# A change to a kernel

A Trainium2 kernel in raw Bass. Each change is traced through the code before it is run; then its result is given, and at the end why.

## The inputs

From the reference program:

~~~python
D_MODEL = 1024
BATCH = 1
SEQ = 1024
DEPTH = 2
DEC_BATCH = 8
DEC_SEQ = 8
PAST_LEN = 4096
PAGE_SIZE = 128
N_A = DEPTH // 2
N_B = DEPTH - N_A
CONV_W = 31
E_A = 2 * D_MODEL
HEAD_DIM = 64
N_HEADS = D_MODEL // HEAD_DIM
E_B = N_HEADS * HEAD_DIM
PLE_DIM = 256
Q_BLOCK = 128
F_BIAS_INIT = 3.0
EPS = 1e-6
kernel_name = 'yoco_conformer_fox_decode_step'
_drawn_inputs = setup_inputs
def setup_inputs(seed: int = 0) -> dict:
    key = jax.random.key(seed)
    ks = jax.random.split(key, 32)
    n_pages = PAST_LEN // PAGE_SIZE
    n_used = DEC_BATCH * n_pages
    n_pool = n_used + max(1, n_used // 4)
    f32 = jnp.float32
    def nrm(k, shape, scale):
        return jax.random.normal(k, shape, f32) * scale
    perm = jax.random.permutation(ks[0], n_pool)
    page_table = perm[:n_used].reshape(DEC_BATCH, n_pages).astype(jnp.int32)
    return {
        'x_prompt': nrm(ks[1], (BATCH, SEQ, D_MODEL), 1.0),
        'x_sample': nrm(ks[2], (DEC_BATCH, DEC_SEQ, D_MODEL), 1.0),
        'state_conv': nrm(ks[3], (N_A, DEC_BATCH, CONV_W - 1, E_A), 1.0),
        'cache_k': nrm(ks[4], (n_pool, PAGE_SIZE, N_HEADS, HEAD_DIM), 1.0),
        'cache_v': nrm(ks[5], (n_pool, PAGE_SIZE, N_HEADS, HEAD_DIM), 1.0),
        'cache_logf': jax.nn.log_sigmoid(F_BIAS_INIT + nrm(ks[6], (n_pool, PAGE_SIZE, N_HEADS), 1.0)),
        'page_table': page_table,
        'p_prompt': nrm(ks[7], (DEPTH, BATCH, SEQ, PLE_DIM), 1.0),
        'p_sample': nrm(ks[8], (DEPTH, DEC_BATCH, DEC_SEQ, PLE_DIM), 1.0),
        'a_norm': 1.0 + nrm(ks[9], (N_A, D_MODEL), 0.02),
        'a_w_in': nrm(ks[10], (N_A, D_MODEL, 3 * E_A), D_MODEL ** -0.5),
        'a_conv_w': nrm(ks[11], (N_A, CONV_W, E_A), CONV_W ** -0.5),
        'a_conv_b': nrm(ks[12], (N_A, E_A), 0.02),
        'a_ln_g': 1.0 + nrm(ks[13], (N_A, E_A), 0.02),
        'a_ln_b': nrm(ks[14], (N_A, E_A), 0.02),
        'a_w_out': nrm(ks[15], (N_A, E_A, D_MODEL), E_A ** -0.5),
        'kv_norm': 1.0 + nrm(ks[16], (D_MODEL,), 0.02),
        'kv_w': nrm(ks[17], (D_MODEL, 2 * E_B + N_HEADS), D_MODEL ** -0.5),
        'kv_k_norm': 1.0 + nrm(ks[18], (HEAD_DIM,), 0.02),
        'kv_f_bias': F_BIAS_INIT + nrm(ks[19], (N_HEADS,), 0.1),
        'b_norm': 1.0 + nrm(ks[20], (N_B, D_MODEL), 0.02),
        'b_w_q': nrm(ks[21], (N_B, D_MODEL, 2 * E_B), D_MODEL ** -0.5),
        'b_q_norm': 1.0 + nrm(ks[22], (N_B, HEAD_DIM), 0.02),
        'b_w_out': nrm(ks[23], (N_B, E_B, D_MODEL), E_B ** -0.5),
        'ple_w': nrm(ks[24], (DEPTH, PLE_DIM, D_MODEL), PLE_DIM ** -0.5),
        'ple_gate_w': nrm(ks[25], (DEPTH, D_MODEL, D_MODEL), D_MODEL ** -0.5),
    }
def setup_inputs(seed=0):
    import zlib
    import numpy as np
    out = dict(_drawn_inputs(seed))
    spreads = {}
    factors = {'cache_logf': 3.185,
     'a_conv_b': 4.768,
     'a_ln_g': 7.443,
     'a_ln_b': 8.0,
     'kv_norm': 2.84,
     'kv_k_norm': 2.833,
     'b_norm': 8.0,
     'b_q_norm': 8.0}
    for name, (base, spread) in spreads.items():
        noise = np.random.default_rng([zlib.crc32(name.encode()), seed]).standard_normal(out[name].shape)
        drawn = base * np.exp(spread * noise) if base else spread * noise
        out[name] = __import__('jax').numpy.asarray(drawn.astype(out[name].dtype))
    for name, factor in factors.items():
        out[name] = (out[name] * factor).astype(out[name].dtype)
    return out
~~~

## The kernel

This version passes the check below. Parts that the changes do not touch are left out, as marked.

~~~python
from contextlib import ExitStack
import concourse.bass as bass
from concourse import mybir
F32 = mybir.dt.float32
F32R = mybir.dt.float32r
BF16 = mybir.dt.bfloat16
I32 = mybir.dt.int32
ALU = mybir.AluOpType
ACT = mybir.ActivationFunctionType
AX_X = mybir.AxisListType.X
ds = bass.ds
P = 128
D = 1024
KD = D // P
SEQ = 1024
DB, DS = 8, 8
RS = DB * DS
# ... lines 18 to 23 left out
H, HD = 16, 64
PAIRS = H // 2
# ... lines 26 to 31 left out
NQ = SEQ // P
# ... lines 33 to 38 left out
U_CONV, U_OUT, U_PLE, U_K, U_V, U_F, U_Q, U_Z, U_TAIL = 0, 48, 64, 72, 80, 88, 89, 97, 105
# ... lines 40 to 42 left out
TILE = 4352
def atleast(eng, sem, value):
    if not isinstance(value, int) or value > 0:
        eng.wait_ge(sem, value)
def flat(ap):
    return ap.rearrange("p a n -> p (a n)")
def build(nc, xT, pT, wA, wO, wP, wB, wW, cw, est, cst, fcon, bcon, ck, cv, clf, ptab,
          yT, cpT, csT, kT, vR, lfT):
    zT = nc.dram_tensor("zT_scr", (NCH, P, R), F32, kind="Internal").ap()
    qT = nc.dram_tensor("qT_scr", (PAIRS, P, R), F32, kind="Internal").ap()
    gT = nc.dram_tensor("gT_scr", (PAIRS, P, R), F32, kind="Internal").ap()
    lfG = nc.dram_tensor("lfG_scr", (DB * H, PAST), F32, kind="Internal").ap()
# ... lines 55 to 60 stand in the diff
        class Map:
            def __init__(self, at):
                self.at = at
            def __call__(self, name, shape, dt=F32):
                n = 2 if dt == BF16 else 4
                for s in shape[1:]:
                    n *= s
                t = nc.alloc_sbuf_tensor_at(name, shape, dt, offset=self.at)
                self.at += (n + 31) // 32 * 32
                assert self.at <= sbuf_end, (name, self.at, sbuf_end)
                return t
        def sem(name):
            return ctx.enter_context(nc.semaphore(name))
        PS = ctx.enter_context(nc.psum_tensor("PS", [P, 8, 512], F32))
# ... lines 75 to 77 left out
        FCON = m("FCON", [P, 3, P])
        IDENT, ONES, BONES = FCON[:, 0, :], FCON[:, 1, :], FCON[:, 2, :]
# ... lines 80 to 89 left out
        HH = m("HH", [P, KD, R], F32R)
        HL = m("HL", [P, KD, R], F32R)
        at_c = m.at
        CC = m("CC", [P, NCH, R])
# ... lines 94 to 96 left out
        WL = [m(f"WL{s}", [P, SLOT], F32R) for s in range(2)]
# ... lines 98 to 130 left out
        KN = m("KN", [P, R])
# ... lines 132 to 134 left out
        PB = [m(f"PB{s}", [P, 3, 512], BF16) for s in range(2)]
        assert m.at <= at_r
# ... lines 137 to 142 stand in the diff
        SMP = [m(f"SMP{s}", [P, 1]) for s in range(2)]
        RIP = [m(f"RIP{s}", [P, 1]) for s in range(2)]
# ... lines 145 to 147 left out
        QD = m("QD", [P, PAIRS, 32])
        OE = m("OE", [P, 2 * HD])
        assert m.at <= at_h
        m = Map(at_h)
        KV = [m(f"KV{s}", [P, GP, D]) for s in range(4)]
        PP = [m("PP0", [P, SEQ])]
        m = Map(at_c)
        SC = m("SC", [P, PAST + P])
        PT = [m(f"PT{s}", [P, SEQ]) for s in range(2)]
        PP.append(m("PP1", [P, SEQ]))
        OD = m("OD", [P, 4 * HD])
        assert m.at <= at_c + 7 * TILE
        m = Map(at_c + 7 * TILE)
        CB = m("CB", [96, PAST + RS], BF16)
# ... lines 162 to 183 stand in the diff
        WOF.append(Map(at_c)("WOF7", [P, D]))
        YS = Map(at_c + 7 * TILE)("YS", [RS, D])
        ZSM = Map(at_c + 8 * TILE)("ZSM", [P, PAIRS, RS])
        s_con, s_pt = sem("con_in"), sem("ptab_in")
        s_xin = [sem(f"xin{k}") for k in range(KD)]
        s_raw = [sem(f"raw_in{s}") for s in range(2)]
        s_hi, s_lo, s_unit = sem("whi"), sem("wlo"), sem("unit_done")
        s_sq0, s_st0, s_sd0, s_rc0 = sem("sq0"), sem("stat0"), sem("sd0"), sem("rstd0")
        s_t0, s_hh, s_h = sem("h_f32"), sem("h_hi"), sem("h_lo")
        s_est = [sem(f"est_in{s}") for s in range(2)]
        s_pad, s_u, s_zst, s_cst = (sem(x) for x in ("pad", "u", "z_out", "state_out"))
        s_prod, s_add, s_tap, s_c, s_csum = (sem(x) for x in ("prod", "add", "tap", "conv", "csum"))
        s_slot, s_eva = sem("slot_mm"), sem("slot_copied")
        s_mmu, s_mu, s_xc, s_sq1, s_var, s_sd1, s_rc1 = (
            sem(x) for x in ("mu_mm", "mu", "xc", "sq1", "var_mm", "sd1", "rstd1"))
        s_sqp = sem("sq1_pairs")
        s_t1, s_y1, s_m, s_mh, s_ml = (sem(x) for x in ("lnx", "lny", "m_f32", "m_hi", "m_lo"))
        s_z1 = [sem(f"z_in{s}") for s in range(2)]
        s_x1in, s_x1 = sem("x_in2"), sem("x1")
        s_xh, s_xl, s_prin, s_ph, s_pl = (sem(x) for x in ("x_hi", "x_lo", "p_in", "p_hi", "p_lo"))
        s_gate, s_sgp, s_t2, s_x2, s_sq2, s_ss2, s_st2, s_sd2, s_rc2 = (
            sem(x) for x in ("gate_mm", "gate_sig", "ple_prod", "x2", "sq2", "sumsq2", "stat2", "sd2", "rstd2"))
        s_g, s_gh, s_gl = sem("hkv_f32"), sem("hkv_hi"), sem("hkv_lo")
        s_kc, s_sq3, s_n, s_rs, s_rc, s_kn, s_kst = (
            sem(x) for x in ("kvq_copy", "sq3", "norm_mm", "norm_sd", "norm_rstd", "normed", "kq_out"))
        s_tr, s_vr, s_vst, s_zc = (sem(x) for x in ("v_transposed", "v_rows", "v_out", "z_silu"))
        s_gst = [sem(f"g_out{s}") for s in range(2)]
# ... lines 211 to 217 stand in the diff
        s_s, s_mx, s_nm, s_p, s_ri, s_pn, s_trp, s_ev, s_pv, s_o, s_ou, s_po = (
            sem(x) for x in ("scores", "row_max", "neg_max", "exp", "rinv", "probs", "p_transposed", "pt",
                             "pv", "o", "out_mm", "out_added"))
        s_dd, s_qn, s_sc, s_dmx, s_gmx, s_gm, s_ex, s_td, s_dv, s_rd, s_ridn, s_od, s_oe, s_oe2, s_to, s_os = (
            sem(x) for x in ("pages_used", "new_scores", "sc_copied", "group_max", "dec_max", "dec_neg_max", "dec_exp",
                             "d_transposed", "ptd", "dec_sum", "dec_rinv", "dec_o", "dec_o_heads", "dec_o_dup",
                             "dec_o_t", "dec_o_done"))
        s_zsm = sem("silu_z_in")
        s_wof, s_oz, s_ys, s_yc, s_yt, s_y = (
            sem(x) for x in ("wof_in", "oz", "ys_mm", "ys", "ys_t", "x3"))
        s_zero, s_braw, s_m4, s_end = sem("zero"), sem("braw_in"), sem("m4_in"), sem("y_out")
        block = ctx.enter_context(nc.Block())
        def paired(eng, n, body):
            for i in (0, 1):
                body(i, i, 0)
            with eng.Fori(1, n // 2 - 1) as i:
                body(2 * i, 0, i)
                body(2 * i + 1, 1, i)
            for i in (n - 2, n - 1):
                body(i, i % 2, i // 2)
        def at(t, i):
            return t[i] if isinstance(i, int) else t[ds(i, 1)].rearrange("x a b -> (x a) b")
# ... lines 240 to 255 left out
        SLOT_BANK = ((0, 1, 2), (3, 4, 0), (1, 2, 3))
# ... lines 257 to 261 left out
        order = (0, 7, 1, 6, 2, 5, 3, 4)
# ... lines 263 to 267 left out
        def started(b):
            return not (isinstance(b, int) and b == 0)
# ... lines 270 to 277 left out
        def _(sp):
            def raw(u, src, s, n=KD * P):
                atleast(sp, s_lo, u - 1)
                sp.dma_start(RAW[s][:, 0:n], src).then_inc(s_raw[s], 16)
# ... lines 282 to 332 left out
            def ple_loads(l, u0):
                with sp.Fori(0, KD // 2) as i:
                    for s in range(2):
                        raw(u0 + 2 * i + s, at(wP[l], 2 * i + s), (u0 + s) % 2, SLOT)
            ple_loads(0, U_PLE)
            for u in range(U_K, U_K + 2):
                raw(u, wB[u - U_K], u % 2)
# ... lines 340 to 349 stand in the diff
                    for kk in range(GP):
                        page = sp.value_load(PTAB[0:1, ds(NPG * b + GP * (t % NG) + kk, 1)], min_val=0,
# ... lines 352 to 354 left out
                        sp.dma_start(KV[t % 4][:, kk, :], at(ck if t < NG else cv, page)).then_inc(s_kv[t % 4], 16)
# ... lines 356 to 358 left out
            sp.wait_ge(s_ou, 16 * DB - 15)
# ... lines 360 to 364 left out
        def group(pe, st, s, xh, xl, nk, ready=None, first=True, last=True, off=0, base=0):
            for k in range(nk):
# ... lines 367 to 369 left out
                for r, (a, b) in enumerate(RCH):
# ... lines 371 to 373 left out
                    mm = pe.matmul(out, WL[s][:, kk], xh[:, k, a:b], start=False, stop=last and k == nk - 1)
            return mm
        def colsum(pe, st, src, first=True, last=True, w=None):
            for r, (a, b) in enumerate(RCH):
                mm = pe.matmul(bank(st, r)[:, 0:b - a], ONES if w is None else w, src[:, a:b], start=first, stop=last)
            return mm
        @block.tensor
        def _(pe):
# ... lines 382 to 385 left out
            def chunk(n, s, i):
                first = isinstance(n, int) and n == 0
                for kind in range(3):
                    w = (s + kind) % 2
                    pe.wait_ge(s_lo, 3 * n + kind + 1)
                    for r, (a, b) in enumerate(RCH):
# ... lines 392 to 396 left out
                        for k in range(KD):
# ... lines 398 to 402 left out
                            mm = pe.matmul(out, WL[w][:, kk], HH[:, k, a:b], start=False, stop=k == KD - 1)
# ... lines 404 to 493 left out
            def att_step(b, par, bh):
                real = not (isinstance(b, int) and b == DB)
                for t in range(16 if real else 1):
                    if real and t > NG:
                        decode_transpose(b, t - NG)
                    if real:
                        scores(b, t, par, bh)
                    if started(b) or t > 0:
                        prompt_transpose(b, t)
                    if t == 0 and started(b):
                        prompt_pv(b - 1, NQ - 1)
                    if real and t < NG:
                        decode_scores(b, t)
                    if t == 0 and started(b):
                        pe.wait_ge(s_oe2, b)
                        pe.wait_ge(s_ev, evacs(b, -1))
                        pe.transpose(PS[:, 6, 0:P], OE[:], IDENT).then_inc(s_to, 1)
                    if real and t > NG:
                        decode_pv(b, t)
                    if started(b) and real:
                        out_product(b, t, par, bh)
                    if real and t >= 2 and t % 2 == 0:
                        prompt_pv(b, t // 2 - 1)
                    if real and t == NG - 1:
                        new_scores(b)
                    if real and t == NG:
                        pe.wait_ge(s_ex, 9 * b + 1)
                        atleast(pe, s_os, b)
                        pe.wait_ge(s_ev, evacs(b, t - 1))
                        pe.transpose(PS[:, 6, 0:P], SC[:, PAST:PAST + P], IDENT).then_inc(s_td, 1)
                        decode_transpose(b, 0)
                        decode_pv(b, t)
# ... lines 526 to 533 stand in the diff
                    out = PS[:, 2 * hl + c, :]
                    pe.matmul(out[:, 0:e - a], BCON[0:96, B_SP + P * hl:B_SP + P * hl + P], CP[par][:, a:e],
                              start=True, stop=False)
# ... lines 537 to 544 stand in the diff
                pe.wait_ge(s_pn, 16 * b + t)
                nb = order[tp // 2] + 1
                for c in range((nb + 3) // 4):
# ... lines 548 to 557 left out
                    for k in range(4 * c, min(nb, 4 * c + 4)):
                        mm = pe.transpose(PS[:, 5 + c, P * (k % 4):P * (k % 4) + P],
                                          PP[tp % 2][:, P * k:P * k + P], IDENT)
                    mm.then_inc(s_trp, 1)
            def decode_scores(b, t):
# ... lines 563 to 570 left out
                for x in range(2):
                    for j in range(4):
                        p = 2 * j + x
                        mm = pe.matmul(PS[32 * j:32 * j + 32, 4, :], QD[:, p, :], KV[t % 4][:, :, P * p:P * p + P],
                                       start=False, stop=x == 1)
                mm.then_inc(s_dd, 1)
            def new_scores(b):
                pe.wait_ge(s_sc, 9 * b + NG)
                out = PS[:, 4, 0:RS]
                pe.matmul(out, BCON[0:96, B_SD:B_SD + P], CB[:, PAST:PAST + RS], start=True, stop=False)
                mn = slice(B_MN + RS * b, B_MN + RS * b + RS) if isinstance(b, int) else ds(B_MN + RS * b, RS)
                pe.matmul(out, BCON[:, B_ID:B_ID + P], BCON[:, mn], start=False, stop=False)
                for x in range(2):
                    for j in range(4):
                        p = 2 * j + x
                        mm = pe.matmul(PS[32 * j:32 * j + 32, 4, 0:RS], QD[:, p, :], KNW[:, p, :],
# ... lines 587 to 601 stand in the diff
                pe.wait_ge(s_dv, 9 * b + j + 1)
                pe.wait_ge(s_ev, evacs(b, NG + j - (2 if j else 1)))
                for kk in range(GP):
                    mm = pe.transpose(PS[:, 6, P * kk:P * kk + P], SC[:, 512 * j + P * kk:512 * j + P * kk + P], IDENT)
                mm.then_inc(s_td, 1)
            def decode_pv(b, t):
# ... lines 608 to 612 left out
                for kk in range(GP):
                    for g in range(4):
                        mm = pe.matmul(PS[32 * g:32 * g + 32, 4, 0:4 * HD], PTD[j % 2][:, kk, 32 * g:32 * g + 32],
# ... lines 616 to 621 left out
                mm.then_inc(s_dd, 1)
            def prompt_pv(b, i):
# ... lines 624 to 627 left out
                for k in range(order[i] + 1):
                    for hl in range(2):
                        mm = pe.matmul(PS[HD * hl:HD * hl + HD, 7, 0:P], VP[:, k, HD * hl:HD * hl + HD],
                                       PT[hl][:, P * k:P * k + P], start=k == 0, stop=k == order[i])
                mm.then_inc(s_pv, 1)
# ... lines 633 to 635 left out
            pe.wait_ge(s_zc, PAIRS)
            steps(pe, att_step)
# ... lines 638 to 650 stand in the diff
                pe.wait_ge(s_wof, 16 * PAIRS)
                for c in range(2):
                    mm = pe.matmul(PS[0:RS, c, :], OS[:, p, :], WOF[p][:, 512 * c:512 * c + 512], start=p == 0,
                                   stop=p == PAIRS - 1)
            mm.then_inc(s_ys, 1)
            pe.wait_ge(s_yc, 1)
            for k in range(KD):
                mm = pe.transpose(PS[:, 2, RS * k:RS * k + RS], YS[:, P * k:P * k + P], FCON[0:RS, 0, 0:RS])
            mm.then_inc(s_yt, 1)
# ... lines 660 to 662 left out
        def _(act):
            def hi(u, half_u, s, n=KD * P, conv=False):
# ... lines 665 to 685 left out
            def sigmoid_b(n, s, fills, r):
# ... lines 687 to 689 left out
                for dst, x, y, dec in u_place(UX[s], r):
                    src = PS[:, SLOT_BANK[0][r], x:y]
# ... lines 692 to 816 left out
            def h_hi(base):
                for k in range(KD):
                    act.wait_ge(s_g, base + k + 1)
                    act.activation(GH[:, k, :], (KN, SQ3)[k % 2][:], ACT.Copy).then_inc(s_gh, 1)
# ... lines 821 to 825 left out
            def norm(p, keys=True):
                act.wait_ge(s_n, p + 1)
                atleast(act, s_kn, p)
                scale, eps = (1.0 / HD, C_EPS) if keys else (1.0, C_EPQ)
# ... lines 830 to 832 left out
                g.then_inc(s_rs, 1)
            def square3(p, s, copies):
# ... lines 835 to 843 stand in the diff
                square3(m, s, m + 1)
            def v_unit(m, s, i):
# ... lines 846 to 851 stand in the diff
                if isinstance(m, int) and m == 0:
                    norm(PAIRS - 1)
            def q_unit(m, s, i):
                hi_next(U_Q, s, i)
                if isinstance(m, int) and m < 2:
# ... lines 857 to 862 stand in the diff
                square3(PAIRS + m, s, 2 * PAIRS + m + 1)
            def z_unit(m, s, i):
                if not (isinstance(m, int) and m == PAIRS - 1):
# ... lines 866 to 871 stand in the diff
                for r, (a, b) in enumerate(RCH):
                    g = act.activation(KC[s][:, a:b], bank(1 - s, r)[:, 0:b - a], ACT.Silu)
# ... lines 874 to 891 left out
            def att_step(b, par, bh):
                real = not (isinstance(b, int) and b == DB)
                for t in range(16 if real else 1):
                    item, hl = order[t // 2], t % 2
                    if real and t > NG:
                        decode_keys_first(b, t)
                    if t == NG:
                        act.wait_ge(s_qn, b + 1)
                        act.activation(SC[:, PAST:PAST + RS], PS[:, 4, 0:RS], ACT.Copy).then_inc(s_sc, 1)
                    if started(b) or t > 0:
                        tp = (t - 1) % 16
                        bb = b if t else b - 1
                        n = P * (order[tp // 2] + 1)
                        atleast(act, s_pv, NQ * bb + tp // 2)
                        for c in range((n + 511) // 512):
                            a, e = 512 * c, min(n, 512 * c + 512)
                            act.wait_ge(s_trp, evacs(bb, tp, c))
                            act.activation(PT[tp % 2][:, a:e], PS[:, 5 + c, 0:e - a], ACT.Copy).then_inc(s_ev, 1)
                    if not real:
                        continue
                    n = P * (item + 1)
                    act.wait_ge(s_nm, 16 * b + t + 1)
                    atleast(act, s_trp, evacs(b, t - 2) if started(b) or t > 1 else 0)
                    act.activation(PP[hl][:, 0:n], PS[:, 2 * hl:2 * hl + 2, :].rearrange("p a n -> p (a n)")[:, 0:n],
                                   ACT.Exp, bias=NMX[hl][:], accum_out=SMP[hl][:]).then_inc(s_p, 1)
                    if t < NG:
                        if isinstance(b, int) and b == t == 0:
                            for s in range(2):
                                act.wait_ge(s_gst[s], 16 * PAIRS // 2)
                        act.wait_ge(s_dd, 16 * b + t + 1)
                        atleast(act, s_td, 9 * b)
                        act.activation(SC[:, 512 * t:512 * t + 512], PS[:, 4, :], ACT.Copy).then_inc(s_sc, 1)
                        continue
                    j = t - NG
                    if j == 0:
                        act.wait_ge(s_gm, b + 1)
                        atleast(act, s_rd, b)
                        dec_exp(NG)
                        dec_exp(0)
                        act.wait_ge(s_td, 9 * b + 1)
                        atleast(act, s_dd, 16 * b)
                        act.activation(PTN[:], PS[0:RS, 6, 0:P], ACT.Copy).then_inc(s_dv, 1)
                    if j < NG - 1:
                        dec_exp(j + 1)
                    if j == 0:
                        decode_keys_first(b, t)
# ... lines 938 to 962 left out
        def _(pool):
            def lo(u, s, n=KD * P):
# ... lines 965 to 989 left out
            def csum(n):
                pool.wait_ge(s_c, n + 1)
                pool.wait_ge(s_csum, n + 1)
                src = tile(CC, n)
# ... lines 994 to 1025 left out
            def p_lo(l):
                for j in range(2):
                    pool.wait_ge(s_ph, 2 * l + j + 1)
                    pool.tensor_tensor(PL[:, j, :], PR[:, j, :], PH[:, j, :].bitcast(F32),
                                       ALU.subtract).then_inc(s_pl, 1)
            def ple(l, u0):
# ... lines 1032 to 1038 left out
                        add2(m - 1)
                paired(pool, KD, unit)
            lo(U_PLE, 0, SLOT)
# ... lines 1042 to 1050 stand in the diff
                pool.dma_start(vR[0:SEQ, cols].rearrange("(c p) n -> p c n", p=P), VR[:, 0:SEQ // P, :]).then_inc(s_vst, 16)
                pool.dma_start(vR[SEQ:R, cols], VR[0:RS, SEQ // P, :]).then_inc(s_vst, 16)
            def store_g(m, s):
                pool.wait_ge(s_zc, m + 1)
                pool.dma_start(at(gT, m), KC[s][:]).then_inc(s_gst[s], 16)
            def store_past(c, s):
# ... lines 1057 to 1068 stand in the diff
                    for hl in range(2):
                        dst = QD[HD * hl:HD * hl + HD, :, :].rearrange("p (j x) n -> p j x n", x=2)[
                            :, :, x, 16 * x + DS * hl:16 * x + DS * hl + DS]
                        src = qT.rearrange("(j x) p n -> p j x n", x=2)[HD * hl:HD * hl + HD, :, x, cols]
                        pool.dma_start(dst, src).then_inc(s_qd, 16)
                hs = slice(H * b, H * b + H) if isinstance(b, int) else ds(H * b, H)
                for x in range(3):
                    pool.dma_start(CB[32 * x:32 * x + H, 0:PAST], cPa[x, hs, :]).then_inc(s_cb, 16)
            def row(t, i, a, e):
                return t[i, :, a:e] if isinstance(i, int) else t[ds(i, 1), :, a:e].rearrange("x a b -> (x a) b")
            def load_vz(b):
                cols = slice(P * b, P * b + P) if isinstance(b, int) else ds(P * b, P)
                pool.dma_start(VP[:], vR[0:SEQ, cols].rearrange("(c p) n -> p c n", p=P)).then_inc(s_vp, 16)
                pool.dma_start(ZP[:], row(gT, b, 0, SEQ)).then_inc(s_zp, 16)
            def pads():
                for s in range(2):
                    pool.wait_ge(s_pst[s], 64)
                for s in range(2):
                    pool.memset(CP[s][:], 0.0).then_inc(s_pad2, 1)
# ... lines 1088 to 1094 left out
                pool.tensor_copy(BCON[:], BRAW[:]).then_inc(s_bcon, 1)
            def new_kv():
                pool.wait_ge(s_vst, 32 * PAIRS)
# ... lines 1098 to 1147 stand in the diff
            paired(pool, PAIRS, k_unit)
            paired(pool, PAIRS, v_unit)
            lo(U_Q, U_Q % 2)
            store_v(PAIRS - 1)
            store_past(PAIRS - 1, 1)
            paired(pool, PAIRS, q_unit)
            paired(pool, PAIRS, z_unit)
            store_g(PAIRS - 1, 1)
# ... lines 1156 to 1162 stand in the diff
                    load_vz(b)
# ... lines 1164 to 1177 stand in the diff
            pool.wait_ge(s_od, DB)
            for p in range(PAIRS):
                pool.dma_start(WOF[p][:], wW[p]).then_inc(s_wof, 16)
            p_lo(1)
            pool.wait_ge(s_ys, 1)
            lo(U_TAIL, U_TAIL % 2, SLOT)
            ple(1, U_TAIL)
        @block.vector
        def _(dve):
# ... lines 1187 to 1256 left out
            for k in range(KD):
                dve.wait_ge(s_xh, k + 1)
                dve.tensor_tensor(XL[:, k, :], X2[:, k, :], XH[:, k, :].bitcast(F32), ALU.subtract).then_inc(s_xl, 1)
# ... lines 1260 to 1263 left out
            def h_split(base, gain):
                for k in range(KD + 1):
# ... lines 1266 to 1270 left out
                    if k > 0:
                        dve.wait_ge(s_gh, base + k)
                        dve.tensor_tensor(GL[:, k - 1, :], (KN, SQ3)[(k - 1) % 2][:], GH[:, k - 1, :].bitcast(F32),
                                          ALU.subtract).then_inc(s_gl, 1)
            def norm(p, s, gain):
                dve.wait_ge(s_rs, p + 1)
# ... lines 1277 to 1282 stand in the diff
                dve.wait_ge(s_tr, m + 1)
                if isinstance(m, int) and m == 0:
                    dve.wait_ge(s_kn, PAIRS)
                else:
                    dve.wait_ge(s_vst, 32 * m)
                for c in range(2):
                    dve.tensor_copy(VR[:, 4 * c:4 * c + 4, :], PS[:, c, :].rearrange("p (c n) -> p c n", n=P))
                dve.tensor_copy(VR[0:RS, SEQ // P, :], PS[0:RS, 2, 0:P]).then_inc(s_vr, 1)
# ... lines 1291 to 1293 left out
            def past_sums():
# ... lines 1295 to 1297 left out
                dve.tensor_tensor_scan(CUM[:, 1:], LFP[:], LFP[:], CUM[:, 0:1], ALU.add, ALU.bypass).then_inc(s_cum, 1)
                dve.wait_ge(s_cum, 2)
# ... lines 1300 to 1305 stand in the diff
                    dve.wait_ge(s_vres, 1 + 4 * c + 2 * x)
                    dve.tensor_scalar(PB[s][:, x, :], v, 1.0, None, ALU.mult).then_inc(s_pb if x == 2 else s_vres, 1)
                    if x < 2:
                        dve.wait_ge(s_vres, 2 + 4 * c + 2 * x)
                        dve.tensor_tensor(v, v, PB[s][:, x, :], ALU.subtract).then_inc(s_vres, 1)
# ... lines 1311 to 1320 left out
            dve.wait_ge(s_unit, U_K - U_OUT)
# ... lines 1322 to 1327 left out
            dve.wait_ge(s_kst, 16 * PAIRS)
# ... lines 1329 to 1341 left out
            dve.tensor_tensor(E, E, S, ALU.mult).then_inc(s_f, 1)
            dve.wait_ge(s_f, 4)
            dve.tensor_tensor(S, E, E, ALU.mult).then_inc(s_f, 1)
            dve.wait_ge(s_f, 5)
            dve.wait_ge(s_kst, 32 * PAIRS)
            dve.tensor_scalar(A, S, 1.0 / 15, 0.0, ALU.mult, ALU.add).then_inc(s_f, 1)
            for j, odd in enumerate((13, 11, 9, 7, 5, 3)):
                dve.wait_ge(s_f, 6 + j)
                dve.scalar_tensor_tensor(out=A, in0=A, scalar=1.0 / odd, in1=S, op0=ALU.add,
                                         op1=ALU.mult).then_inc(s_f, 1)
            dve.wait_ge(s_f, 12)
# ... lines 1353 to 1371 left out
            def att_step(b, par, bh):
                real = not (isinstance(b, int) and b == DB)
                for t in range(16 if real else 1):
                    item, hl = order[t // 2], t % 2
# ... lines 1376 to 1399 left out
                    if t == NG and real:
                        dve.wait_ge(s_sc, 9 * b + NG + 1)
                        dve.tensor_reduce(MXD[:, NG:NG + 1], SC[:, PAST:PAST + RS], AX_X, ALU.max).then_inc(s_dmx, 1)
# ... lines 1403 to 1407 left out
                    if real:
                        dve.wait_ge(s_p, 16 * b + t + 1)
                        atleast(dve, s_pn, 16 * b + t - 1)
                        dve.reciprocal(RIP[hl][:], SMP[hl][:]).then_inc(s_ri, 1)
                        dve.wait_ge(s_ri, 16 * b + t + 1)
                        dve.tensor_scalar(PP[hl][:, 0:n], PP[hl][:, 0:n], RIP[hl][:], None, ALU.mult).then_inc(s_pn, 1)
                    if t == 0 and started(b):
                        prompt_o(b - 1, NQ - 1, 1 - par)
                        dve.wait_ge(s_to, b)
                        cols = slice(DS * b - DS, DS * b) if isinstance(b, int) else ds(DS * b - DS, DS)
                        for x in range(2):
                            src = PS[HD * x:HD * x + HD, 6, 0:P].rearrange("p (j x q) -> p j x q", x=2, q=DS)[:, :, x, :]
# ... lines 1420 to 1426 stand in the diff
                        dve.tensor_tensor(x, PS[:, 5, :], x, ALU.add).then_inc(s_po, 1)
                    if not real:
                        continue
                    if t >= 2 and hl == 0:
                        prompt_o(b, t // 2 - 1, par)
# ... lines 1432 to 1435 left out
            def prompt_o(b, i, par):
                dve.wait_ge(s_pv, NQ * b + i + 1)
                if i == 0:
                    dve.wait_ge(s_zp, 16 * (b + 1))
                    if not (isinstance(b, int) and b < 2):
                        dve.wait_ge(s_ou, 16 * b - 16)
                c = slice(P * order[i], P * order[i] + P)
                dve.tensor_tensor(OP[par][:, c], PS[:, 7, 0:P], ZP[:, c], ALU.mult).then_inc(s_o, 1)
# ... lines 1444 to 1505 left out
    for part in range(3):
        bcon[32 * part + hq // DS, B_SD + hq] = 1
        for hl in range(2):
# ... lines 1509 to 1547 left out
~~~

## The check

Each version is built for the chip and then run in the instruction-level simulator with its race detector on. The run must end, and the outputs must be finite and agree with the reference within bounds. A version can fail by a data race, a semaphore race, a deadlock, NaN or inf, wrong values, a read of memory that it has not written, or a refusal by the build. The simulator fills memory that was never written with NaN and refuses most reads of bytes that still belong to an earlier tile.

## Change 1, to the kernel above

~~~diff
--- before.py
+++ after.py
@@ -55,6 +55,8 @@
     cPr = nc.dram_tensor("cPr_scr", (3, H, SEQ), BF16, kind="Internal").ap()
     cPa = nc.dram_tensor("cPa_scr", (3, DB * H, PAST), BF16, kind="Internal").ap()
     cNw = nc.dram_tensor("cNw_scr", (3, H, RS), BF16, kind="Internal").ap()
+    kX = nc.dram_tensor("kX_scr", (PAIRS, 2, P, SEQ), F32, kind="Internal").ap()
+    qX = nc.dram_tensor("qX_scr", (PAIRS, 2, P, SEQ), F32, kind="Internal").ap()
     with ExitStack() as ctx:
         sbuf_base = (nc.sbuf_base + 31) // 32 * 32
         sbuf_end = nc.sbuf_usable_end
@@ -137,6 +139,8 @@
         VR = Map(at_c + 3 * TILE)("VR", [P, R // P + 1, P])
         VRES = LFP
         FPB = Map(at_c + 3 * TILE)("FPB", [H, 3, R], BF16)
+        KNH = [Map(m.at - 2 * 3072)("KNH0", [P, SEQ], F32R)]
+        KNL = [Map(at_c + 6 * TILE)("KNL0", [P, SEQ], F32R)]
         m = Map(at_x + KD * R * 4)
         NMX = [m(f"NMX{s}", [P, 1]) for s in range(2)]
         MXP = [m(f"MXP{s}", [P, 1]) for s in range(2)]
@@ -162,22 +166,23 @@
         CP = [m(f"CP{s}", [96, SEQ], BF16) for s in range(2)]
         BCON = m("BCON", [P, B_BF], BF16)
         M4 = m("M4", [P, B_N - B_M4])
-        KNW = m("KNW", [P, PAIRS, RS])
         VNW = m("VNW", [RS, D])
         BRAW = Map(m.at)("BRAW", [P, B_BF])
-        KT = [m("KT0", [P, SEQ])]
-        QT = [m("QT0", [P, SEQ])]
-        VP = m("VP", [P, NQ, P])
+        KX = [m("KX0", [P, 2, SEQ], F32R)]
+        KNH.append(Map(m.at)("KNH1", [P, SEQ], F32R))
         ZP = m("ZP", [P, SEQ])
+        KNL.append(Map(m.at)("KNL1", [P, SEQ], F32R))
+        QI = [m(f"QI{s}", [P, 3, P], F32R) for s in range(4)]
         PTN = m("PTN", [RS, P])
         assert m.at <= at_r
         m = Map(at_r)
-        KT.append(m("KT1", [P, SEQ]))
-        QT.append(m("QT1", [P, SEQ]))
+        KX.append(m("KX1", [P, 2, SEQ], F32R))
         OP = [m(f"OP{s}", [P, SEQ]) for s in range(2)]
-        WOP = [m(f"WOP{s}", [P, D]) for s in range(2)]
+        WOP = m("WOP", [P, D])
         PTD = [m(f"PTD{s}", [P, GP, P]) for s in range(2)]
         OS = m("OS", [P, PAIRS, RS])
+        VP = m("VP", [P, NQ, P])
+        KNW = m("KNW", [P, PAIRS, RS])
         m = Map(at_c + 9 * TILE)
         WOF = [m(f"WOF{p}", [P, D]) for p in range(PAIRS - 1)]
         assert m.at <= at_r
@@ -211,7 +216,9 @@
         s_fl, s_f, s_fe, s_fst = (sem(x) for x in ("fl", "logf_step", "logf_exp", "logf_out"))
         s_lfg, s_lfp, s_cum, s_pb, s_vres = (sem(x) for x in ("past_logf_gathered", "past_logf_in", "past_cum", "past_parts", "past_residual"))
         s_pst = [sem(f"past_out{s}") for s in range(2)]
-        s_q, s_wo = [sem(f"kq_in{s}") for s in range(2)], [sem(f"wo_in{s}") for s in range(2)]
+        s_q, s_wo = [sem(f"keys_in{s}") for s in range(2)], [sem(f"wo_in{s}") for s in range(2)]
+        s_qi = [sem(f"queries_in{s}") for s in range(4)]
+        s_knh, s_knl, s_kx = sem("normed_hi"), sem("normed_lo"), sem("parts_out")
         s_kv = [sem(f"pages_in{s}") for s in range(4)]
         s_pad2, s_bcon, s_knw, s_qd, s_cb, s_vp, s_zp = (
             sem(x) for x in ("pads", "bias_con", "new_kv_in", "qd_in", "cb_in", "v_in", "z_in"))
@@ -340,10 +347,31 @@
             sp.wait_ge(s_lfg, 16 * NPG * DB)
             sp.wait_ge(s_sd2, 1)
             sp.dma_start(LFP[:], lfG).then_inc(s_lfp, 16)
-            with sp.Fori(1, 16) as i:
-                for s in range(2):
-                    raw(U_K + 2 * i + s, at(wB, 2 * i + s), s)
-            raw(U_TAIL - 1, wB[U_TAIL - 1 - U_K], 0)
+            def store_normed(p, dst):
+                sp.wait_ge(s_kn, p + 1)
+                sp.dma_start(dst, KN[:]).then_inc(s_kst, 16)
+            def store_key_parts(p):
+                sp.wait_ge(s_knh, p + 1)
+                sp.dma_start(kX[p, 0, 0:HD], KNH[0][0:HD, :].bitcast(F32)).then_inc(s_kx, 16)
+                sp.dma_start(kX[p, 1, HD:P], KNH[0][HD:P, :].bitcast(F32)).then_inc(s_kx, 16)
+                sp.wait_ge(s_knl, p + 1)
+                sp.dma_start(kX[p, 0, HD:P], KNL[0][0:HD, :].bitcast(F32)).then_inc(s_kx, 16)
+                sp.dma_start(kX[p, 1, 0:HD], KNL[0][HD:P, :].bitcast(F32)).then_inc(s_kx, 16)
+            def store_query_parts(p):
+                sp.wait_ge(s_knh, PAIRS + p + 1)
+                sp.dma_start(qX[p, 0], KNH[1][:].bitcast(F32)).then_inc(s_kx, 16)
+                sp.wait_ge(s_knl, PAIRS + p + 1)
+                sp.dma_start(qX[p, 1], KNL[1][:].bitcast(F32)).then_inc(s_kx, 16)
+            for u in range(U_K + 2, U_TAIL):
+                raw(u, wB[u - U_K], u % 2)
+                if U_K + 5 <= u < U_K + 5 + PAIRS:
+                    store_normed(u - U_K - 5, kT[u - U_K - 5])
+                if U_Q + 5 <= u < U_Q + 5 + PAIRS:
+                    store_normed(PAIRS + u - U_Q - 5, qT[u - U_Q - 5])
+                if U_K + 6 <= u < U_K + 6 + PAIRS:
+                    store_key_parts(u - U_K - 6)
+                if U_Q + 6 <= u < U_Q + 6 + PAIRS:
+                    store_query_parts(u - U_Q - 6)
             sp.wait_ge(s_unit, U_TAIL - U_OUT)
             def pages(b):
                 for t in range(16):
@@ -526,8 +554,11 @@
             def scores(b, t, par, bh):
                 item, hl = order[t // 2], t % 2
                 n = P * (item + 1)
+                queries = QI[t // 2 % 4]
                 if t == 0:
-                    pe.wait_ge(s_q[par], 80 * (bh + 1))
+                    pe.wait_ge(s_q[par], 64 * (bh + 1))
+                if hl == 0:
+                    pe.wait_ge(s_qi[t // 2 % 4], 96 * b + 48 * (t // 8 + 1))
                 atleast(pe, s_p, 16 * b + t - 1)
                 for c in range((n + 511) // 512):
                     a, e = 512 * c, min(n, 512 * c + 512)
@@ -537,8 +568,9 @@
                     if e == n:
                         pe.matmul(out[:, n - P - a:n - a], BCON[:, B_ID:B_ID + P], BCON[:, B_MD:B_MD + P],
                                   start=False, stop=False)
-                    mm = pe.matmul(out[:, 0:e - a], QT[par][HD * hl:HD * hl + HD, P * item:P * item + P],
-                                   KT[par][HD * hl:HD * hl + HD, a:e], start=False, stop=True)
+                    pe.matmul(out[:, 0:e - a], queries[:, hl, :], KX[par][:, hl, a:e], start=False, stop=False)
+                    mm = pe.matmul(out[:, 0:e - a], queries[HD * hl:HD * hl + HD, 2, :],
+                                   KX[par][HD * hl:HD * hl + HD, hl, a:e], start=False, stop=True)
                 mm.then_inc(s_s, 1)
             def prompt_transpose(b, t):
                 tp = (t - 1) % 16
@@ -587,15 +619,16 @@
                                        start=False, stop=x == 1)
                 mm.then_inc(s_qn, 1)
             def out_product(b, t, par, bh):
-                half, mo = t // 8, t % 8
+                half, mo = t % 2, t // 2
                 pe.wait_ge(s_ev, evacs(b, t - 1, 0))
                 atleast(pe, s_po, 16 * b - 16 + t)
+                if t % 8 == 0:
+                    pe.wait_ge(s_wo[t // 8], 16 * b)
                 if t == 0:
-                    pe.wait_ge(s_wo[1 - par], 16 * (bh + par))
                     pe.wait_ge(s_o, NQ * b - 1)
-                if t == 8:
+                if t == 1:
                     pe.wait_ge(s_o, NQ * b)
-                pe.matmul(PS[:, 5, :], WOP[1 - par][:, P * mo:P * mo + P],
+                pe.matmul(PS[:, 5, :], WOP[:, P * mo:P * mo + P],
                           OP[1 - par][:, 512 * half:512 * half + 512], start=True, stop=True).then_inc(s_ou, 1)
             def decode_transpose(b, j):
                 pe.wait_ge(s_ex, 9 * b + j + 2)
@@ -638,13 +671,16 @@
             for u in range(2 * KD):
                 if u == 0:
                     pe.wait_ge(s_o, NQ * DB)
-                    pe.wait_ge(s_wo[1], 16 * DB // 2)
+                    pe.wait_ge(s_wo[0], 16 * DB)
+                if u == KD:
+                    pe.wait_ge(s_wo[1], 16 * DB)
+                if u == 0:
                     pe.wait_ge(s_od, DB)
                     pe.wait_ge(s_os, DB)
                     pe.wait_ge(s_po, 16 * (DB - 1))
                 if u >= 4:
                     pe.wait_ge(s_po, 16 * (DB - 1) + u - 3)
-                pe.matmul(PS[:, 3 + u % 4, :], WOP[1][:, P * (u // 2):P * (u // 2) + P],
+                pe.matmul(PS[:, 3 + u % 4, :], WOP[:, P * (u // 2):P * (u // 2) + P],
                           OP[1][:, 512 * (u % 2):512 * (u % 2) + 512], start=True, stop=True).then_inc(s_ou, 1)
             pe.wait_ge(s_oz, 1)
             for p in range(PAIRS):
@@ -835,9 +871,19 @@
                 atleast(act, s_n, p)
                 act.wait_ge(s_kc, copies)
                 act.activation(SQ3[:], KC[s][:], ACT.Square).then_inc(s_sq3, 1)
+            def parts_hi(p, phase):
+                act.wait_ge(s_kn, p + 1)
+                if phase == 0:
+                    atleast(act, s_kx, 64 * p)
+                else:
+                    act.wait_ge(s_kx, 64 * PAIRS + 32 * (p - PAIRS))
+                atleast(act, s_knl, p)
+                act.activation(KNH[phase][:], KN[:, 0:SEQ], ACT.Copy).then_inc(s_knh, 1)
             def k_unit(m, s, i):
                 hi_next(U_K, s, i)
                 atleast(act, s_kn, m - 1)
+                if not (isinstance(m, int) and m < 2):
+                    parts_hi(m - 2, 0)
                 copy_out(U_K + m, s)
                 if not (isinstance(m, int) and m == 0):
                     norm(m - 1)
@@ -846,6 +892,7 @@
                 hi_next(U_V, s, i)
                 if isinstance(m, int) and m < 2:
                     act.wait_ge(s_kn, PAIRS - 1 + m)
+                    parts_hi(PAIRS - 2 + m, 0)
                 else:
                     act.wait_ge(s_tr, m - 1)
                 copy_out(U_V + m, s)
@@ -857,6 +904,7 @@
                     act.wait_ge(s_tr, PAIRS - 1 + m)
                 else:
                     act.wait_ge(s_kn, PAIRS + m - 1)
+                    parts_hi(PAIRS + m - 2, 1)
                 copy_out(U_Q + m, s)
                 if not (isinstance(m, int) and m == 0):
                     norm(PAIRS + m - 1, keys=False)
@@ -866,6 +914,7 @@
                     hi_next(U_Z, s, i)
                 if isinstance(m, int) and m < 2:
                     act.wait_ge(s_kn, 2 * PAIRS - 1 + m)
+                    parts_hi(2 * PAIRS - 2 + m, 1)
                 else:
                     act.wait_ge(s_gst[s], 16 * i)
                 act.wait_ge(s_unit, U_Z + m + 1 - U_OUT)
@@ -1042,9 +1091,6 @@
             p_lo(0)
             ple(0, U_PLE)
             add2(KD - 1)
-            def store_kn(p, dst):
-                pool.wait_ge(s_kn, p + 1)
-                pool.dma_start(dst, KN[:]).then_inc(s_kst, 16)
             def store_v(m):
                 cols = slice(m * P, m * P + P) if isinstance(m, int) else ds(m * P, P)
                 pool.wait_ge(s_vr, m + 1)
@@ -1057,12 +1103,23 @@
                 cols = slice(c * 512, c * 512 + 512) if isinstance(c, int) else ds(c * 512, 512)
                 pool.wait_ge(s_pb, c + 1)
                 pool.dma_start(cPa[:, :, cols].rearrange("x h n -> h x n"), PB[s][:]).then_inc(s_pst[s], 16)
-            def load_kq(b, par):
-                pool.dma_start(KT[par][:], row(kT, b, 0, SEQ)).then_inc(s_q[par], 16)
-                pool.dma_start(QT[par][:], row(qT, b, 0, SEQ)).then_inc(s_q[par], 16)
+            def load_keys(b, par):
+                src = kX[b] if isinstance(b, int) else kX[ds(b, 1)].rearrange("x h p n -> (x h) p n")
+                pool.dma_start(KX[par][:].bitcast(F32), src.rearrange("h p n -> p h n")).then_inc(s_q[par], 16)
+                load_bias(b, par)
+            def load_bias(b, par):
                 hs = slice(2 * b, 2 * b + 2) if isinstance(b, int) else ds(2 * b, 2)
                 for x in range(3):
                     pool.dma_start(CP[par][32 * x:32 * x + 2, :], cPr[x, hs, :]).then_inc(s_q[par], 16)
+            def load_queries(b, i):
+                cols = slice(P * order[i], P * order[i] + P)
+                hi, lo = [qX[b, x, :, cols] if isinstance(b, int) else
+                          qX[ds(b, 1), x, :, cols].rearrange("x p n -> (x p) n") for x in range(2)]
+                dst = QI[i % 4]
+                for half in range(2):
+                    pool.dma_start(dst[HD * half:HD * half + HD, 0:2, :].bitcast(F32),
+                                   hi.rearrange("(h d) n -> d h n", d=HD)).then_inc(s_qi[i % 4], 16)
+                pool.dma_start(dst[:, 2, :].bitcast(F32), lo).then_inc(s_qi[i % 4], 16)
             def load_qc(b):
                 cols = slice(SEQ + DS * b, SEQ + DS * b + DS) if isinstance(b, int) else ds(SEQ + DS * b, DS)
                 for x in range(2):
@@ -1098,50 +1155,57 @@
                 pool.dma_start(KNW[:], kT[:, :, SEQ:R].rearrange("a p n -> p a n")).then_inc(s_knw, 16)
                 pool.dma_start(VNW[:], vR[SEQ:R, :]).then_inc(s_knw, 16)
             def queries():
+                forget_out()
+                pool.wait_ge(s_fst, 48)
                 pool.wait_ge(s_kst, 32 * PAIRS)
                 pool.wait_ge(s_bcon, 1)
                 pool.wait_ge(s_pad2, 4)
-                pool.dma_start(KT[0][:], kT[0, :, 0:SEQ]).then_inc(s_q[0], 16)
-                pool.dma_start(QT[0][:], qT[0, :, 0:SEQ]).then_inc(s_q[0], 16)
+                pool.wait_ge(s_kx, 96 * PAIRS)
                 load_qc(0)
+                load_keys(0, 0)
+                for x in range(4):
+                    load_queries(0, x)
             def forget_out():
                 pool.wait_ge(s_f, F_STEPS)
                 pool.dma_start(lfT, FL[0:H, :]).then_inc(s_fst, 16)
                 pool.dma_start(cPr.rearrange("x h n -> h x n"), FPB[:, :, 0:SEQ]).then_inc(s_fst, 16)
                 pool.dma_start(cNw.rearrange("x h n -> h x n"), FPB[:, :, SEQ:R]).then_inc(s_fst, 16)
             def biases():
-                pool.wait_ge(s_fst, 48)
-                for x in range(3):
-                    pool.dma_start(CP[0][32 * x:32 * x + 2, :], cPr[x, 0:2, :]).then_inc(s_q[0], 16)
                 for x in range(3):
                     pool.dma_start(CB[32 * x:32 * x + H, PAST:PAST + RS], cNw[x]).then_inc(s_cb, 16)
-                pool.wait_ge(s_gst[0], 64)
-                load_vz(0)
             q_work = {0: pads, 1: pads_cb, 6: constants, 7: new_kv}
-            z_work = {1: queries, 6: forget_out, 7: biases}
+            z_work = {6: queries, 7: biases}
+            def parts_lo(p, phase):
+                pool.wait_ge(s_knh, p + 1)
+                if phase == 0:
+                    atleast(pool, s_kx, 64 * p)
+                else:
+                    pool.wait_ge(s_kx, 64 * PAIRS + 32 * (p - PAIRS))
+                pool.tensor_tensor(KNL[phase][:], KN[:, 0:SEQ], KNH[phase][:].bitcast(F32),
+                                   ALU.subtract).then_inc(s_knl, 1)
             def k_unit(m, s, i):
                 lo_next(U_K, s, i)
-                if not (isinstance(m, int) and m == 0):
-                    store_kn(m - 1, at(kT, m - 1))
+                if not (isinstance(m, int) and m < 2):
+                    parts_lo(m - 2, 0)
             def v_unit(m, s, i):
                 lo_next(U_V, s, i)
-                if isinstance(m, int) and m == 0:
-                    store_kn(PAIRS - 1, kT[PAIRS - 1])
-                else:
+                if isinstance(m, int) and m < 2:
+                    parts_lo(PAIRS - 2 + m, 0)
+                if not (isinstance(m, int) and m == 0):
                     store_v(m - 1)
                     store_past(m - 1, 1 - s)
             def q_unit(m, s, i):
                 lo_next(U_Q, s, i)
-                if not (isinstance(m, int) and m == 0):
-                    store_kn(PAIRS + m - 1, at(qT, m - 1))
+                if not (isinstance(m, int) and m < 2):
+                    parts_lo(PAIRS + m - 2, 1)
                 if isinstance(m, int) and m in q_work:
                     q_work[m]()
             def z_unit(m, s, i):
                 if not (isinstance(m, int) and m == PAIRS - 1):
                     lo_next(U_Z, s, i)
-                if isinstance(m, int) and m == 0:
-                    store_kn(2 * PAIRS - 1, qT[PAIRS - 1])
-                else:
+                if isinstance(m, int) and m < 2:
+                    parts_lo(2 * PAIRS - 2 + m, 1)
+                if not (isinstance(m, int) and m == 0):
                     store_g(m - 1, 1 - s)
                 if isinstance(m, int) and m in z_work:
                     z_work[m]()
@@ -1156,7 +1220,12 @@
             pool.wait_ge(s_unit, U_TAIL - U_OUT)
             for s in range(2):
                 pool.wait_ge(s_gst[s], 16 * PAIRS // 2)
+            load_vz(0)
             pool.memset(SC[:, PAST + RS:], 0.0).then_inc(s_pad2, 1)
+            def load_wo(b, part):
+                half = slice(4 * P * part, 4 * P * part + 4 * P)
+                src = wW[b, :, half] if isinstance(b, int) else wW[ds(b, 1), :, half].rearrange("x a n -> (x a) n")
+                pool.dma_start(WOP[:, half], src).then_inc(s_wo[part], 16)
             def att_step(b, par, bh):
                 if started(b):
                     pool.wait_ge(s_o, NQ * b)
@@ -1164,14 +1233,26 @@
                 last = isinstance(b, int) and b == DB - 1
                 if not last:
                     atleast(pool, s_s, 16 * b)
-                    load_kq(b + 1, 1 - par)
-                if started(b) and not (isinstance(b, int) and b == 1):
-                    pool.wait_ge(s_ou, 16 * b - 16)
-                pool.dma_start(WOP[par][:], at(wW, b)).then_inc(s_wo[par], 16)
+                    load_keys(b + 1, 1 - par)
+                if started(b):
+                    atleast(pool, s_ou, 16 * b - 16)
+                    load_wo(b - 1, 1)
+                for x in range(4, 8):
+                    pool.wait_ge(s_s, 16 * b + 2 * x - 6)
+                    load_queries(b, x)
+                if started(b):
+                    pool.wait_ge(s_ou, 16 * b - 8)
+                load_wo(b, 0)
                 if not last:
                     pool.wait_ge(s_qn, b + 1)
                     load_qc(b + 1)
-            paired(pool, DB, att_step)
+                    for x in range(4):
+                        pool.wait_ge(s_s, 16 * b + 2 * x + 10)
+                        load_queries(b + 1, x)
+            for b in range(DB):
+                att_step(b, b % 2, b // 2)
+            pool.wait_ge(s_ou, 16 * DB - 16)
+            load_wo(DB - 1, 1)
             pool.wait_ge(s_qn, DB)
             pool.dma_start(ZSM[:], gT[:, :, SEQ:R].rearrange("a p n -> p a n")).then_inc(s_zsm, 16)
             pool.wait_ge(s_o, NQ * DB)
@@ -1277,6 +1358,7 @@
                 dve.reciprocal(RS3[:], RS3[:]).then_inc(s_rc, 1)
                 dve.wait_ge(s_rc, p + 1)
                 atleast(dve, s_kst, 16 * p)
+                atleast(dve, s_knl, p)
                 dve.scalar_tensor_tensor(out=KN[:], in0=KC[s][:], scalar=CST[:, gain:gain + 1], in1=RS3[:],
                                          op0=ALU.mult, op1=ALU.mult).then_inc(s_kn, 1)
             def rows_first(m):
@@ -1300,6 +1382,8 @@
                 dve.tensor_scalar(VRES[:], CUM[:, 1:], CUM[:, PAST:], -1.0, ALU.subtract, ALU.mult).then_inc(s_vres, 1)
             def past_parts(c, s, i):
                 v = VRES[:, c * 512:(c + 1) * 512] if isinstance(c, int) else VRES[:, ds(c * 512, 512)]
+                if isinstance(c, int) and c == 0:
+                    dve.wait_ge(s_kx, 64 * PAIRS)
                 if not (isinstance(c, int) and c < 2):
                     dve.wait_ge(s_pst[s], 16 * i)
                 for x in range(3):
@@ -1420,7 +1504,7 @@
                             o = dve.tensor_copy(OS[HD * x:HD * x + HD, :, cols], src)
                         o.then_inc(s_os, 1)
                     if started(b) and real:
-                        half, mo = t // 8, t % 8
+                        half, mo = t % 2, t // 2
                         dve.wait_ge(s_ou, 16 * b - 16 + t + 1)
                         atleast(dve, s_po, 16 * b - 32 + t + 1 if not (isinstance(b, int) and b == 1) else 0)
                         x = X2[:, mo, 512 * half:512 * half + 512]
~~~

### Trace

**1. Hunks, in order.**
- DRAM: new `kX_scr` and `qX_scr`.
- SBUF: `KNH[0]` at `m.at - 2 * 3072`, the bytes of the two `PB` tiles. `KNL[0]` at `at_c + 6 * TILE`.
- SBUF: `KT`/`QT` become `KX`. `KNH1`, `ZP`, `KNL1` and `QI` share a region. `VP` and `KNW` move after `OS`; `WOP` becomes one tile.
- Semaphores: `s_qi`, `s_knh`, `s_knl`, `s_kx`.
- SP: the loop over units 74 to 104 is unrolled, and stores of normed tiles and of parts are mixed in.
- PE: `scores` uses hi/lo operands with new waits; `out_product` and the tail use the single `WOP`.
- ACT: `parts_hi` in the k, v, q and z units.
- Pool: `parts_lo`, `load_keys`, `load_queries`, `load_wo`; `queries`, `forget_out` and `load_vz(0)` move; `att_step` is unrolled.
- DVE: `norm` waits on `s_knl`; `past_parts(0)` waits on `s_kx`; `out_product`'s half/mo order changes.

**2. Space.** The first region removes `KNW` 2048, `KT0` 4096, `QT0` 4096 and `VP` 4096, 14336 bytes in all. It adds `KX0` 8192 and four `QI` of 1536, also 14336. Those balance. The `at_r` region loses 8192 (`KT1`, `QT1`) and 4096 (one `WOP`), and gains 8192, 4096 and 2048, a net 2048. The limit there depends on left-out lines, so that total cannot be formed.

**3. `KN` reuse.** Could DVE overwrite `KN` while ACT, Pool or the store still read it? `norm(p)` waits `s_kst >= 16 * p` and `s_knl >= p`. `parts_lo(p-1)` itself waits `s_knh >= p`, so the ACT read is done before that subtract. Three readers, two waits, and the third is implied: `atleast(dve, s_knl, p)` closes it.

**4. Key loop, a middle trip, p = 3.** SP at u = 80 issues `raw(80)`, which waits `s_lo >= 79`, that is `lo` of unit 78. It then waits `s_kn >= 4` for `store_normed(3)`. DVE's `norm(3)` needs `s_kst >= 48` (`store_normed(2)` at u = 79) and `s_knl >= 3` (Pool `parts_lo(2)` in `k_unit(4)`). `parts_hi(2)` needs `s_kx >= 128`, from `store_key_parts(0)` and `(1)` at u = 78 and 79. All of those lie earlier on SP, and `raw(79)` needs only `lo(77)`, from Pool's `k_unit(4)` ahead of `parts_lo(2)`. The middle of the key loop moves.

**5. Which unit `lo_next` splits.** Its body is left out, but callers fix it. After the v units Pool calls `lo(U_Q, U_Q % 2)`, unit 89, so `v_unit(7)` supplies 88 = `U_F`. The z units skip `lo_next` at m = 7, where the next unit would be 105 = `U_TAIL`, split explicitly later. So unit m of a phase splits base + m + 1. PE's `pe.wait_ge(s_lo, 3 * n + kind + 1)` shows the count is the unit number plus one. Hence `raw(u)`'s `atleast(sp, s_lo, u - 1)` means that unit u - 2 has been split.

**6. Last keys against the past sums.** `KNH[0]` lies on `PB`, hence the new line `dve.wait_ge(s_kx, 64 * PAIRS)` in `past_parts` at c = 0. Can 512 be reached in time? Each `store_key_parts` adds four increments of 16, so 512 needs p = 7. The guard `U_K + 6 <= u < U_K + 6 + PAIRS` puts p = 7 at u = 85, after `raw(85, ...)` in the same trip.
- `raw(85)` waits `s_lo >= 84`, that is `lo(83)`.
- Unit 83 is `U_V + 3`, split by Pool's `lo_next` in `v_unit(2)`.
- Before it, `v_unit(1)` runs `lo(82)`, `parts_lo(7, 0)`, `store_v(0)`, then `store_past(0, 0)`.
- `store_past(0)` executes `pool.wait_ge(s_pb, c + 1)`, `s_pb >= 1`.
- `s_pb` rises only at the end (x == 2) of `past_parts(0)`, which first waits `s_kx >= 512`.

The circle is SP `raw(85)` → Pool `v_unit(2)` → Pool `store_past(0)` → DVE `past_parts(0)` → SP `store_key_parts(7)`.

**7. Can another increment break the circle?** When SP stands at `raw(85)`, the parts stored are p = 0 to 6: u = 84 gives 84 - 78 = 6. `s_kx` is at most 7 * 64 = 448. Query parts also add to `s_kx`, but start at u = 89 + 6 = 95, later on the same SP queue. `s_lo` stands at 83 after `lo(82)`. The only printed splitter of weights is Pool's `lo`. Pool's instructions wait in program order, so `lo(83)` cannot pass the blocked `store_past(0)`. The Python test `isinstance(c, int) and c == 0` is met, because `paired` calls its first two bodies with plain integers. The DVE call site of `past_parts` is left out, but Pool's wait for `s_pb >= 1` needs that call wherever it stands. Nothing in the printed lines escapes the circle.

**8. Remaining places, briefly.** Query parts: p = 7 is at u = 102, whose `raw` needs `lo(100)`, from `z_unit(2)`. `queries` waits `s_kx >= 768` only in `z_unit(6)`, so that wait has room; the contrast with step 6 is that its consumer sits four units later. `WOP` first half: `load_wo(b, 0)` follows `s_ou >= 16 * b - 8`, after the eight products with mo 0 to 3 of the previous pair; the counts agree. `QI` slots: `load_queries(b, 4)` waits `s_s >= 16 * b + 2`, both heads of item 0 having been read; this closes. `KX` operands are F32R on both sides, contraction 128 then 64 with matching start partitions.

**9. Overlaps that cannot be decided.** Whether `KNL[0]` at `at_c + 6 * TILE` meets a live tile during the key phase depends on left-out allocations. No printed line shows a conflict, so the verdict does not rest on it.

**10. Weighing.** The cycle of step 6 is independent of schedule: `raw(85)` needs a split that Pool issues only after a chunk whose buffer is released by the store queued behind `raw(85)`. No race or wrong value before it is shown by the printed code. The run is expected to stop in the V phase, with SP on `s_lo`, Pool on `s_pb` and DVE on `s_kx`. The forecast is a deadlock.

Verdict before the run: it deadlocks (chance of passing: 4 in 100).

### Result

The version deadlocked.

~~~text
DeadlockException: Deadlock detected!
simulate(): machine quiescent with 43 timeline(s) still parked — deadlock:
  core 0 I-13543: parked on SemWait { wait: SyncWait { sync_type: semaphore, id: 114, ant_name: Some("unit_done"), wait_mode: sem_ge_reg, wait_value: None, wait_reg: Some("Activation_tmp_13540") }, receive_overhead_ns: 8 }
  core 0 I-15386: parked on SemWait { wait: SyncWait { sync_type: semaphore, id: 189, ant_name: Some("past_parts"), wait_mode: sem_ge_imm, wait_value: Some(1), wait_reg: None }, receive_overhead_ns: 8 }
  core 0 I-1656: parked on SemWait { wait: SyncWait { sync_type: semaphore, id: 113, ant_name: Some("wlo"), wait_mode: sem_ge_imm, wait_value: Some(84), wait_reg: None }, receive_overhead_ns: 0 }
  core 0 I-17212: parked on SemWait { wait: SyncWait { sync_type: semaphore, id: 203, ant_name: Some("parts_out"), wait_mode: sem_ge_imm, wait_value: Some(512), wait_reg: None }, receive_overhead_ns: 11 }
  core 0 I-7335: parked on SemWait { wait: SyncWait { sync_type: semaphore, id: 113, ant_name: Some("wlo"), wait_mode: sem_ge_reg, wait_value: None, wait_reg: Some("PE_tmp_7332") }, receive_overhead_ns: 29 }
[cut]
~~~

## Trying a fix

Step 6: `wlo` 84 is SP's `raw(85)`, `past_parts` 1 Pool's `store_past(0)`, `parts_out` 512 DVE's `past_parts(0)`; the list is cut. `store_key_parts(7)` must precede `raw(85)`. DVE's bare `s_kst` waits likely free `KN`, which parts now read too; they need `s_knl`, as `norm` has.

~~~diff
--- before.py
+++ after.py
@@ -369,6 +369,8 @@
                 if U_Q + 5 <= u < U_Q + 5 + PAIRS:
                     store_normed(PAIRS + u - U_Q - 5, qT[u - U_Q - 5])
-                if U_K + 6 <= u < U_K + 6 + PAIRS:
+                if U_K + 6 <= u < U_K + 5 + PAIRS:
                     store_key_parts(u - U_K - 6)
+                if u == U_K + 4 + PAIRS:
+                    store_key_parts(PAIRS - 1)
                 if U_Q + 6 <= u < U_Q + 6 + PAIRS:
                     store_query_parts(u - U_Q - 6)
@@ -1411,4 +1413,5 @@
             dve.wait_ge(s_unit, U_F + 1 - U_OUT)
             dve.wait_ge(s_kst, 16 * PAIRS)
+            dve.wait_ge(s_knl, PAIRS)
             dve.wait_ge(s_vst, 32 * PAIRS)
             h_split(KD, C_BN)
@@ -1429,4 +1432,5 @@
             dve.wait_ge(s_f, 5)
             dve.wait_ge(s_kst, 32 * PAIRS)
+            dve.wait_ge(s_knl, 2 * PAIRS)
             dve.tensor_scalar(A, S, 1.0 / 15, 0.0, ALU.mult, ALU.add).then_inc(s_f, 1)
             for j, odd in enumerate((13, 11, 9, 7, 5, 3)):
~~~

At u = 84 SP stores parts 6 and then 7. Pool's stand at `store_past(0)` shows that `parts_lo(7, 0)` was issued, so `s_knh` and `s_knl` reach 8 without `raw(85)`; `s_kx` reaches 512 and the circle opens. The two added waits count 8 and 16 subtracts, whose stores belong to trips no later than those behind the `s_kst` counts. The overlap of `KNL[0]`, `KNH[1]` and `KNW` with unprinted tiles remains the main risk of a hidden race. Chance of passing: 70 in 100.

The patched version passed the check.

The run confirms that the patched version passes in the simulator; it was not run on a chip. The move cures the deadlock and keeps the change, but `raw(85)` now waits behind parts 7. "whose stores belong to trips no later" is false for `parts_lo(15, 1)`: its own parts leave at u = 102; the stores it waits for end at u = 101. "they need `s_knl`" is false of the wait for 8, which adds no order: the `s_vst` wait after it needs `store_v(PAIRS - 1)`, which Pool issues behind `store_past(0)`, so `past_parts(0)` came earlier on DVE, and its wait for `s_kx` 512 already follows SP's `s_knl` wait for 8. What both waits guard rests on left-out lines.

## Why change 1 failed

The rule comes from the code: a wait on a queue cannot be met by an instruction queued behind what it holds up. Before the change SP's loop held only loads, Pool stored the normed tiles, and `past_parts` had no wait on a store from SP.

A chip would hang too: the waits are real semaphore waits, and the Trainium skill's "Debugging Trainium Hangs" names an unsatisfiable set of waits as a usual cause.

The trace in hindsight. The forecast was right; steps 6 and 7 decided it, and their counts hold. Step 3 is too broad: it checked only the overwrite in `norm`, and after the last pair no `norm` follows to wait for `parts_lo(15, 1)`. The patched version waits for `s_knl` before `A` is written. That `A` lies on `KN` is inferred, since its allocation is left out, and the failing run did not show this hazard. Step 5 inferred the unit numbers from the callers, and the failing run agrees: `wlo` had not reached 84 while Pool waited for `past_parts` 1. Step 9's doubt about `KNL[0]` and step 2's unformed total for the `at_r` region did not show as a failure in the patched version's run.

To carry over. When a wait is added on stores issued from a prefetching queue, find the trip that issues the last store it counts and check that every wait ahead of that store on the queue can be met without anything that the new wait holds up.
